# Two-layer modulated block: grouped attention, MLPs and a DFT long convolution

A Trainium2 kernel in raw Bass, and a series of changes to it. Each change is traced through the code, then its result is given.

Weights arrive as 180 packed units; for each, ACT makes a rounded `whi`, DVE the remainder `wlo`, and PE forms the product from three matmuls per chunk with split activations. Each engine runs its own instruction stream and its own `Fori` loops, and the streams are ordered only by semaphores whose counts rise through the run, so waits are written as absolute values such as `u + 1` or `c0 + j + 1`. Layer 0 is attention followed by an MLP in four `quarter` passes; layer 1 is a long convolution through DFT tables followed by the same MLP form. In a quarter, eight units give squared ReLU activations in `ghi` and `glo`, and eight more give partial outputs that ACT copies to `S[:, 8 + j % 2, :]` and DVE adds into `y`. `boundary` normalises, updates the residual `x` and, except in `boundary(3)`, builds the next operand in `hhi` and `hlo`.

## The inputs

The reference program's inputs, by name, type and shape:

~~~text
x: float32 [1, 512, 1024]
c: float32 [1, 1024]
ctx: float32 [1, 256, 1024]
c_ctx: float32 [1024]
ada_w: float32 [2, 1024, 6144]
ada_b: float32 [2, 6144]
norm_g: float32 [2, 4, 1024]
mlp_w1: float32 [2, 1024, 4096]
mlp_w2: float32 [2, 4096, 1024]
ga_w_in: float32 [1, 1024, 1536]
ga_q_gain: float32 [1, 128]
ga_k_gain: float32 [1, 128]
ga_w_out: float32 [1, 1024, 1024]
hy_w_in: float32 [1, 1024, 3072]
hy_conv_w: float32 [1, 3, 3072]
hy_conv_b: float32 [1, 3072]
hy_f_w1: float32 [1, 33, 64]
hy_f_b1: float32 [1, 64]
hy_f_w2: float32 [1, 64, 64]
hy_f_b2: float32 [1, 64]
hy_f_w3: float32 [1, 64, 4096]
hy_f_freq: float32 [1, 2, 64]
hy_skip: float32 [1, 2, 1024]
hy_w_out: float32 [1, 1024, 1024]
ssm_w_in: float32 [0, 1024, 5184]
ssm_conv_w: float32 [0, 3, 3072]
ssm_conv_b: float32 [0, 3072]
ssm_dt_bias: float32 [0, 2, 32]
ssm_a_log: float32 [0, 2, 32]
ssm_d: float32 [0, 32]
ssm_norm_g: float32 [0, 2048]
ssm_w_out: float32 [0, 2048, 1024]
na_w_in: float32 [0, 1024, 3072]
na_rpb: float32 [0, 16, 15, 31]
na_w_out: float32 [0, 1024, 1024]
~~~

## The kernel

This version passes the check below. Parts that the changes do not touch are left out, as marked.

~~~python
import math
from contextlib import ExitStack
import concourse.bass as bass
import concourse.mybir as mybir
import numpy as np
F32 = mybir.dt.float32
F32R = mybir.dt.float32r
ALU = mybir.AluOpType
ACT = mybir.ActivationFunctionType
AX = mybir.AxisListType
P = 128
D = 1024
KC = D // P
NT = 512
NC = 256
NK = NT + NC
KT = NK // P
HD = 128
NH = 8
NKV = 2
GROUP = NH // NKV
QT = NT // P
EPS = 1e-6
FH = 64
NFEAT = 33
GRID_W = 64
QUARTERS = 4
QKV_UNITS = 12
OUT_UNITS = 8
MLP_UNITS = QUARTERS * 16
HY_UNITS = 24
U_QKV = 0
U_OUT0 = U_QKV + QKV_UNITS
U_MLP0 = U_OUT0 + OUT_UNITS
U_HY = U_MLP0 + MLP_UNITS
U_OUT1 = U_HY + HY_UNITS
U_MLP1 = U_OUT1 + OUT_UNITS
UNITS = U_MLP1 + MLP_UNITS
AHEAD = 3
ADA_BATCHES = [16, 32, 16, 24, 8]
ADA_START = [0, 16, 48, 64, 88]
C_G, C_AB, C_QG, C_KG = 0, 64, 160, 161
C_CW, C_CB, C_SK, C_F = 162, 234, 258, 274
NCOLS = 280
CE, CO, SE, SO, CEI, SEI = range(6)
TWO_PI_A = 6.28125
TWO_PI_B = float(np.float32(2 * math.pi - 6.28125))
TWO_PI_C = float(np.float32(2 * math.pi - 6.28125 - TWO_PI_B))
MAGIC = 12582912.0
def build(nc, xT, ctxT, cT, cols, wpack, apack, fw1, fw2, fw3, featsT, decay, tables, consts, ropes, fdram, out):
    with ExitStack() as ctx:
        def sb(name, shape, dt=F32, stack=ctx):
            return stack.enter_context(nc.sbuf_tensor(name, shape, dt))
        def sem(name):
            return ctx.enter_context(nc.semaphore(name))
# ... lines 56 to 64 left out
        S = sb("scratch", [P, 12, NT])
# ... lines 66 to 101 left out
        AB = ctx.enter_context(nc.psum_tensor("bank01", [P, 2, NT], F32))
        B2 = ctx.enter_context(nc.psum_tensor("bank2", [P, NT], F32))
        B3 = ctx.enter_context(nc.psum_tensor("bank3", [P, NT], F32))
        SC = ctx.enter_context(nc.psum_tensor("bank45", [P, 2, NT], F32))
        SD = ctx.enter_context(nc.psum_tensor("bank67", [P, 2, NT], F32))
        SCD = (SC, SD)
# ... lines 108 to 169 left out
        plo_done = sem("plo_done")
        pv_done = sem("pv_done")
        ohi_done = sem("ohi_done")
        olo_done = sem("olo_done")
        relu_done = sem("relu_done")
        g_full = sem("g_full")
        ghi_done = sem("ghi_done")
        g_done = sem("g_done")
        part_done = sem("part_done")
        y_done = sem("y_done")
        y_zero = sem("y_zero")
        u_raw = sem("u_raw")
# ... lines 182 to 202 left out
        FPAIR = ((ghi, glo), (hhi, hlo))
        HF = (fs[:, 8, :], S[:, 4, :])
        FE = (fs[:, 9, :], S[:, 5, :])
        HB = fs[:, 10, :]
        DEC = (fs[:, 11, :], S[:, 9, :])
        JOBS = []
# ... lines 209 to 214 left out
        ROPE = [n for n, job in enumerate(JOBS) if job[3] is not None]
        SCORE = [b[:, :, :].rearrange("p a b -> p (a b)")[:, 0:NK] for b in SCD]
        PROB = [S[:, 2 * n:2 * n + 2, :].rearrange("p a b -> p (a b)")[:, 0:NK] for n in range(2)]
        FP, FP_, FQ, FQ_ = (araw[:, n // 2, n % 2 * NT:(n % 2 + 1) * NT] for n in range(4))
        SPEC = (S[:, 10, :], es[:, 2, :], S[:, 11, :], S[:, 8, :])
        def jobs_of(t):
            return [(n, job) for n, job in enumerate(JOBS) if job[0] == t]
        NQ = NH * QT
        STAGES = [(0, 0), (0, 1), (1, 0), (1, 1)]
        UNITS_V, UNITS_X1, UNITS_X2 = U_HY, U_HY + 8, U_HY + 16
        BETWEEN = [UNITS_V + 4, UNITS_X1, UNITS_X1 + 4, UNITS_X2]
        BOUND = [(0, 1, 0, 2, 0, 24), (0, 3, 1, 0, 1, 0), (1, 1, 1, 2, 1, 24), (1, 3, None, None, None, None)]
        NORMS_BEFORE = 2
        FCOL = {n: C_F + n for n in range(4)}
        def f(ap):
            return ap.bitcast(F32)
        def gcol(l, n, j):
            return gain[:, l, n, j:j + 1]
        def shift(l, t, j, v=0):
            return mods[:, l, t + j, v:v + 1]
        class Own:
            def __init__(self, eng, s):
                self.eng, self.s, self.n = eng, s, 0
            def __call__(self, ins):
                self.n += 1
                ins.then_inc(self.s, 1)
                self.eng.wait_ge(self.s, self.n)
        @block.sync
        def _(sp):
# ... lines 244 to 251 left out
            def load_decay(n):
                q, tt = divmod(n, 4)
                sp.dma_start(DEC[n % 2], decay[q // 2, tt]).then_inc(decay_in[n % 2], 16)
# ... lines 255 to 272 left out
            sp.dma_start(ctxs[:, :, :], ctxT).then_inc(ctx_in, 16)
            with sp.Fori(1, UNITS // 2) as i:
                for s in range(2):
                    sp.wait_ge(hi_done, 2 * i + s - 1)
# ... lines 277 to 284 left out
        def _(pool):
            nc.gpsimd.memset(epst[:, :], EPS).then_inc(eps_set, 1)
            def load_ada(a0, turns):
                with pool.Fori(0, turns) as i:
                    for s in range(2):
                        if a0:
                            pool.wait_ge(ada_done, a0 + 2 * i + s - 1)
                        pool.dma_start(araw[:, s, :], apack[a0 + 2 * i + s]).then_inc(ada_in[s], 16)
# ... lines 293 to 330 left out
        def _(act):
            own = Own(act, own_act)
            A = nc.scalar.activation
            def prep(u, s, r):
                act.wait_ge(raw_in[r], (u - r) * 8 + 16)
                if not isinstance(u, int) or u >= 4:
                    act.wait_ge(unit_done, u - 3)
                A(whi[:, s, :], raw[:, r, :], ACT.Copy).then_inc(hi_done, 1)
            def square_sum(b, src, n, after):
                for j in range(KC):
                    m = b * KC + j
                    after(j)
                    if m >= 2:
                        act.wait_ge(ss_done, m - 1)
                    A(S[:, 10 + j % 2, 0:n], src[:, j, :], ACT.Square).then_inc(sq_done, 1)
            def root(b, dst, n):
                act.wait_ge(ss_done, KC * (b + 1))
                A(dst[:, 0:n], B2[:, 0:n], ACT.Sqrt, scale=1.0 / D, bias=epst[:, 0:1]).then_inc(sd_done, 1)
            def operand_hi(k, hi, l, t, v, buf):
                for j in range(KC):
                    act.wait_ge(ht_done, k * KC + j + 1)
                    A(hi[:, j, :], buf[:, j, :], ACT.Identity, bias=shift(l, t, j, v)).then_inc(hhi_done, 1)
            act.wait_ge(small_in, 96)
            A(ce[:, :, :], cs[:, :, :], ACT.Exp, scale=-1.0).then_inc(silu_e, 1)
            act.wait_ge(table_in, 16)
            A(thi[:, :, :], S[:, 0:6, :], ACT.Copy).then_inc(thi_done, 1)
            for k in range(2):
                act.wait_ge(sin_arg, k + 1)
                A(S[0:FH, 7 + k, :], S[0:FH, 9, :], ACT.Sin).then_inc(sin_done, 1)
            prep(0, 0, 0)
            prep(1, 1, 1)
            for q in range(5):
                for n in range(4 * q, min(4 * q + 4, 16)):
# ... lines 364 to 367 left out
                    act.wait_ge(eo_full, 2 * n + 1)
                    A(hi[:, tt, :], FE[n % 2], ACT.Copy).then_inc(eo_hi, 1)
                    act.wait_ge(eo_full, 2 * n + 2)
                    A(hi[:, 4 + tt, :], HF[n % 2], ACT.Copy).then_inc(eo_hi, 1)
                if q >= 1:
                    for ft in range(2):
                        m = 2 * (q - 1) + ft
                        act.wait_ge(fdft_done, m + 1)
                        if m:
                            act.wait_ge(fout_done, 4 * m)
                        A(S[:, 10, :], SC[:, 1, :], ACT.Copy).then_inc(fodd_done, 1)
                        A(S[:, 11, :], SD[:, 1, :], ACT.Copy).then_inc(fodd_done, 1)
            act.wait_ge(fout_done, 32)
            square_sum(0, ctxs, NC, lambda j: act.wait_ge(ctx_in, 16))
# ... lines 382 to 386 left out
            root(1, S[:, 9, :], NT)
            operand_hi(1, hhi, 0, 0, 0, y)
            prep(2, 2, 0)
            for t in range(QKV_UNITS + 2):
                if t < QKV_UNITS:
                    prep(t + AHEAD, (t + AHEAD) % 4, (t + AHEAD) % 2)
                for n, (_, ps, w, r, key, hi, lo) in jobs_of(t - 2):
                    act.wait_ge(job_full, n + 1)
                    A(hi, S[:, 10 + r % 2, :] if r is not None else S[:, 8 + n % 2, 0:w], ACT.Copy).then_inc(job_hi, 1)
                for n, (_, ps, w, r, key, hi, lo) in jobs_of(t - 1):
                    act.wait_ge(job_ss, n + 1)
                    if n >= 2:
                        act.wait_ge(job_qn, n - 1)
                    A(S[:, 6 + n % 2, 0:w], B2[:, 0:w], ACT.Sqrt, scale=1.0 / HD, bias=epst[:, 0:1]).then_inc(job_sd, 1)
                if t < QKV_UNITS:
                    act.wait_ge(unit_done, t + 1)
                if t < NKV:
                    for half in range(2):
                        ps = SCD[t][:, half, 0:3 * P].rearrange("p (a b) -> p a b", a=3)
                        ins = A(vhi[:, 3 * half:3 * half + 3, t, :], ps, ACT.Copy)
                        if half == 0:
                            own(ins)
                    ins.then_inc(evac_done, 1)
                for i, (n, (_, ps, w, r, key, hi, lo)) in enumerate(jobs_of(t)):
                    if n >= 2:
                        act.wait_ge(job_ss, n - 1)
                    A(S[:, 4 + n % 2, 0:w], ps, ACT.Square).then_inc(job_sq, 1)
                    if n >= 4:
                        act.wait_ge(job_lo, n - 3)
                    ins = A(S[:, n % 4, 0:w], ps, ACT.Copy)
                    if i + 1 < len(jobs_of(t)):
                        own(ins)
                    else:
                        ins.then_inc(evac_done, 1)
            for n in range(NQ + 5):
                m = (n - 6) // 2
                if n >= 6 and n % 2 == 0:
                    act.wait_ge(pv_done, m + 1)
                    A(hhi[:, m // 2, (m % 2) * 2 * P:(m % 2 + 1) * 2 * P],
                      B2[:, (m % 2) * 2 * P:(m % 2 + 1) * 2 * P], ACT.Copy).then_inc(ohi_done, 1)
                if n < NQ:
                    act.wait_ge(nmax_done, n + 1)
                    if n >= 2:
                        act.wait_ge(pt_done, n - 1)
                    A(PROB[n % 2], SCORE[n % 2], ACT.Exp, bias=nmax[:, n % 2:n % 2 + 1],
                      accum_out=rsum[:, n % 2:n % 2 + 1]).then_inc(exp_done, 1)
                m = n - 2
                if 0 <= m < NQ:
                    act.wait_ge(pt_done, m + 1)
                    if m >= 4:
                        act.wait_ge(pv_done, m // 2 - 1)
                    A(phi[:, m // 2 % 2, :, (m % 2) * P:(m % 2 + 1) * P].rearrange("p (a b) c -> p a b c", a=2),
                      AB[:, :, 0:3 * P].rearrange("p a (b c) -> p a b c", b=3), ACT.Copy).then_inc(phi_done, 1)
            act.wait_ge(olo_done, NQ // 2)
            for half in range(2):
                if half:
                    act.wait_ge(tlo_done, 2)
                act.dma_start(es[:, 0:3, :], tables[:, 3 * half:3 * half + 3, :]).then_inc(table2_in, 16)
                act.wait_ge(table2_in, 16 * (half + 1))
                A(t2hi[:, 3 * half:3 * half + 3, :], es[:, 0:3, :], ACT.Copy).then_inc(thi_done, 1)
            def out_units(u0):
                with act.Fori(0, OUT_UNITS // 4) as i:
                    for s in range(4):
                        u = u0 + 4 * i + s
                        prep(u + AHEAD, (s + AHEAD) % 4, (s + AHEAD) % 2)
                        act.wait_ge(unit_done, u + 1)
                        A(S[:, 4 * i + s, :], AB[:, s % 2, :], ACT.Copy).then_inc(evac_done, 1)
            def boundary(b):
                nb = 2 * b + NORMS_BEFORE
                if b % 2 == 0:
                    square_sum(nb, y, NT, lambda j: act.wait_ge(evac_done, (U_MLP0, U_MLP1)[b // 2]))
                else:
                    square_sum(nb, y, NT, lambda j: act.wait_ge(y_done, b // 2 * 32 + 24 + j + 1))
                root(nb, S[:, 8, :], NT)
                if b == 3:
                    return
                square_sum(nb + 1, x, NT, lambda j: act.wait_ge(x_done, b * KC + j + 1))
                root(nb + 1, S[:, 9, :], NT)
                operand_hi(b + 2, hhi, BOUND[b][4], BOUND[b][5], 0, y)
            def quarter(l, q, last=False):
                u0 = (U_MLP0, U_MLP1)[l] + 16 * q
                c0 = l * 32 + 8 * q
                for j in range(8):
                    prep(u0 + j + AHEAD, (j + AHEAD) % 4, (j + AHEAD) % 2)
                    act.wait_ge(unit_done, u0 + j + 1)
                    if j < 2:
                        act.wait_ge(y_done, c0)
                        act.wait_ge(g_done, c0)
                    else:
                        act.wait_ge(g_done, c0 + j - 1)
                    A(S[:, 8 + j % 2, :], AB[:, j % 2, :], ACT.Relu).then_inc(evac_done, 1)
                    act.wait_ge(evac_done, u0 + j + 1)
                    A(S[:, 10 + j % 2, :], S[:, 8 + j % 2, :], ACT.Square).then_inc(g_full, 1)
                    act.wait_ge(g_full, c0 + j + 1)
                    A(ghi[:, j, :], S[:, 10 + j % 2, :], ACT.Copy).then_inc(ghi_done, 1)
                for j in range(8):
                    u = u0 + 8 + j
                    if not last or u + AHEAD < UNITS:
                        prep(u + AHEAD, (j + AHEAD) % 4, (j + AHEAD) % 2)
                    act.wait_ge(unit_done, u + 1)
                    if j >= 2:
                        act.wait_ge(y_done, c0 + j - 1)
                    A(S[:, 8 + j % 2, :], AB[:, j % 2, :], ACT.Copy).then_inc(evac_done, 1)
            out_units(U_OUT0)
            boundary(0)
            with act.Fori(0, QUARTERS) as q:
                quarter(0, q)
            boundary(1)
            def hy_unit(n):
                u = U_HY + n
                act.wait_ge(unit_done, u + 1)
                if n:
                    act.wait_ge(tap_done, n)
                centre = y[:, n, :] if n < KC else es[:, 1, :]
                own(A(centre, AB[:, n % 2, :], ACT.Identity, scale=col[:, C_CW + 24 + n:C_CW + 25 + n],
                      bias=col[:, C_CB + n:C_CB + n + 1]))
                A(es[:, 0, :], AB[:, n % 2, :], ACT.Copy).then_inc(evac_done, 1)
            def hy_prep(n):
                u = U_HY + n + AHEAD
                prep(u, u % 4, u % 2)
            for n in range(4):
                hy_prep(n)
                hy_unit(n)
            for k, (o, c) in enumerate(STAGES):
                for tt in range(4):
                    act.wait_ge(zt_done, 4 * k + tt + 1)
                    A(zhi[:, tt, :], SCD[tt // 2][:, tt % 2, :], ACT.Copy).then_inc(zhi_done, 1)
                for i in range(4):
                    j = 4 * c + i
                    A(y[:, j, :], y[:, j, :], ACT.Copy,
                      scale=col[:, C_SK + 8 * o + j:C_SK + 8 * o + j + 1]).then_inc(skip_done, 1)
                for s in range(4):
                    n = 4 * (k + 1) + s
                    m = 2 * k + s // 2
                    hy_prep(n)
                    if s % 2 == 0:
                        act.wait_ge(dft_done, m + 1)
                        if m:
                            act.wait_ge(spec_lo, 4 * m)
                        A(S[:, 9, :], SC[:, 1, :], ACT.Copy).then_inc(odd_done, 1)
                        A(S[:, 10, :], SD[:, 1, :], ACT.Copy).then_inc(odd_done, 1)
                    else:
                        for e in range(4):
                            act.wait_ge(spec_full, 4 * m + e + 1)
                            A(ghi[:, 2 * e + s // 2, :], SPEC[e], ACT.Copy).then_inc(spec_hi, 1)
                    hy_unit(n)
            for n in range(20, 24):
                hy_prep(n)
                hy_unit(n)
            for j in range(KC):
                act.wait_ge(tap_done, 24 if j >= 4 else 20)
                act.wait_ge(unit_done, U_HY + 24)
                A(ghi[:, j, :], y[:, j, :], ACT.Copy).then_inc(z3_hi, 1)
            act.wait_ge(z3_lo, KC)
            out_units(U_OUT1)
            boundary(2)
            with act.Fori(0, QUARTERS - 1) as q:
                quarter(1, q)
            quarter(1, QUARTERS - 1, last=True)
            boundary(3)
        @block.vector
        def _(dve):
            own = Own(dve, own_dve)
            TT = nc.vector.tensor_tensor
            STT = nc.vector.scalar_tensor_tensor
            TS = nc.vector.tensor_scalar
            def prep(u, s, r):
                dve.wait_ge(hi_done, u + 1)
                TT(wlo[:, s, :], raw[:, r, :], f(whi[:, s, :]), ALU.subtract).then_inc(lo_done, 1)
            def inverse_root(nb, dst, w):
                dve.wait_ge(sd_done, nb + 1)
                nc.vector.reciprocal(dst[:, 0:w], dst[:, 0:w]).then_inc(rs_done, 1)
                dve.wait_ge(rs_done, nb + 1)
            def operand(k, src, buf, rs, gains, hi, lo, l, t, v):
                w = hi.shape[2]
                def lo_part(j):
                    dve.wait_ge(hhi_done, k * KC + j + 1)
                    STT(lo[:, j, :], buf[:, j, :], shift(l, t, j, v), f(hi[:, j, :]), ALU.add,
                        ALU.subtract).then_inc(h_done, 1)
                for j in range(KC):
                    STT(buf[:, j, :], src[:, j, :], gains[:, j:j + 1], rs[:, 0:w], ALU.mult,
                        ALU.mult).then_inc(ht_done, 1)
                    if j:
                        lo_part(j - 1)
                lo_part(KC - 1)
# ... lines 572 to 579 left out
                def scaled(dst, m, g, v=0):
                    return STT(dst, mods[:, l, 8 * m:8 * m + 8, v], 1.0, col[:, C_G + 8 * g:C_G + 8 * g + 8], ALU.add, ALU.mult)
                def gated(dst, m, g):
                    return TT(dst, mods[:, l, 8 * m:8 * m + 8, 0], col[:, C_G + 8 * g:C_G + 8 * g + 8], ALU.mult)
                if b == 0:
                    own(scaled(gainc[:, :], 1, 0, 1))
                    last = scaled(gain[:, 0, 0, :], 1, 0)
                elif b == 1:
                    own(gated(gain[:, 0, 1, :], 2, 1))
                    own(scaled(gain[:, 0, 2, :], 4, 2))
                    last = gated(gain[:, 0, 3, :], 5, 3)
                elif b == 2:
                    last = scaled(gain[:, 1, 0, :], 1, 4)
                elif b == 3:
                    own(gated(gain[:, 1, 1, :], 2, 5))
                    last = scaled(gain[:, 1, 2, :], 4, 6)
                else:
                    last = gated(gain[:, 1, 3, :], 5, 7)
                last.then_inc(mod_done, 1)
                dve.wait_ge(mod_done, b + 1)
            dve.wait_ge(silu_e, 1)
            own(nc.vector.tensor_scalar_add(ce[:, :, :], ce[:, :, :], 1.0))
            own(nc.vector.reciprocal(ce[:, :, :], ce[:, :, :]))
            TT(ce[:, :, :], ce[:, :, :], cs[:, :, :], ALU.mult).then_inc(silu_done, 1)
            nc.vector.tensor_scalar_mul(qg[:, :], col[:, C_QG:C_QG + 1], HD ** -0.5)
            dve.wait_ge(thi_done, 1)
            TT(tlo[:, :, :], S[:, 0:6, :], f(thi[:, :, :]), ALU.subtract).then_inc(tlo_done, 1)
            arg, turns = S[0:FH, 9, :], S[0:FH, 11, :]
            for k in range(2):
                dve.wait_ge(fmlp_done, k + 1)
                if k:
                    dve.wait_ge(sin_done, 1)
                own(TS(arg, B2[0:FH, :], col[0:FH, FCOL[k]:FCOL[k] + 1], col[0:FH, FCOL[2 + k]:FCOL[2 + k] + 1],
                       ALU.add, ALU.mult))
                own(TS(turns, arg, 1.0 / (2 * math.pi), MAGIC, ALU.mult, ALU.add))
                own(nc.vector.tensor_scalar_add(turns, turns, -MAGIC))
                for part in (TWO_PI_A, TWO_PI_B, TWO_PI_C):
                    own(STT(arg, turns, -part, arg, ALU.mult, ALU.add))
                TS(arg, arg, 3.1415925, -3.1415925, ALU.min, ALU.max).then_inc(sin_arg, 1)
            prep(0, 0, 0)
            prep(1, 1, 1)
            def eo_los(n):
                q, tt = divmod(n, 4)
                hi, lo = FPAIR[q % 2]
                dve.wait_ge(eo_hi, 2 * n + 2)
                TT(lo[:, tt, :], FE[n % 2], f(hi[:, tt, :]), ALU.subtract).then_inc(eo_lo, 1)
                TT(lo[:, 4 + tt, :], HF[n % 2], f(hi[:, 4 + tt, :]), ALU.subtract).then_inc(eo_lo, 1)
            for q in range(5):
                for n in range(4 * q, min(4 * q + 4, 16)):
                    tt = n % 4
                    dve.wait_ge(gen_done, n + 1)
                    dve.wait_ge(decay_in[n % 2], 16 * (n // 2 + 1))
                    if n >= 2:
                        dve.wait_ge(eo_lo, 2 * n - 2)
                    own(TT(HF[n % 2], AB[:, 0, :], DEC[n % 2], ALU.mult))
# ... lines 635 to 661 left out
            dve.wait_ge(filt_out, 8 * 16)
            operand(1, x, y, S[:, 9, :], gain[:, 0, 0, :], hhi, hlo, 0, 0, 0)
            prep(2, 2, 0)
            for t in range(QKV_UNITS + 2):
                if t < QKV_UNITS:
                    prep(t + AHEAD, (t + AHEAD) % 4, (t + AHEAD) % 2)
                if t < NKV:
                    dve.wait_ge(evac_done, t + 1)
# ... lines 670 to 673 left out
                for n, (_, ps, w, r, key, hi, lo) in jobs_of(t - 2):
                    if r is not None:
                        dve.wait_ge(rope_in, 16)
                        dve.wait_ge(job_rot, r + 1)
# ... lines 678 to 698 left out
            def o_lo(m):
                dve.wait_ge(ohi_done, m + 1)
                cols_ = slice((m % 2) * 2 * P, (m % 2 + 1) * 2 * P)
                TT(hlo[:, m // 2, cols_], B2[:, cols_], f(hhi[:, m // 2, cols_]), ALU.subtract).then_inc(olo_done, 1)
            for n in range(NQ + 5):
                m = n - 3
                if 0 <= m < NQ:
                    dve.wait_ge(phi_done, m + 1)
                    for half in range(2):
                        at = slice(3 * half, 3 * half + 3)
                        TT(plo[:, m // 2 % 2, at, (m % 2) * P:(m % 2 + 1) * P],
                           AB[:, half, 0:3 * P].rearrange("p (b c) -> p b c", b=3),
                           f(phi[:, m // 2 % 2, at, (m % 2) * P:(m % 2 + 1) * P]), ALU.subtract).then_inc(plo_done, 1)
                if n < NQ:
                    dve.wait_ge(score_done, n + 1)
                    if n >= 2:
# ... lines 715 to 717 left out
                m = n - 1
                if 0 <= m < NQ:
                    dve.wait_ge(exp_done, m + 1)
                    if m >= 2:
# ... lines 722 to 731 left out
            def preps(u0, groups):
                with dve.Fori(0, groups) as i:
                    for s in range(4):
                        prep(u0 + 4 * i + s + AHEAD, (s + AHEAD) % 4, (s + AHEAD) % 2)
            def boundary(b):
                nb = 2 * b + NORMS_BEFORE
                lg, ng, lo_, no_, ls, ts = BOUND[b]
                inverse_root(nb, S[:, 8, :], NT)
                for j in range(KC):
                    own(STT(y[:, j, :], y[:, j, :], gcol(lg, ng, j), S[:, 8, :], ALU.mult, ALU.mult))
                    TT(x[:, j, :], x[:, j, :], y[:, j, :], ALU.add).then_inc(x_done, 1)
                if b == 3:
                    return
                inverse_root(nb + 1, S[:, 9, :], NT)
                dve.wait_ge(x_done, KC * (b + 1))
                operand(b + 2, x, y, S[:, 9, :], gain[:, lo_, no_, :], hhi, hlo, ls, ts, 0)
                modulation(b + 2)
            def quarter(l, q, last=False):
                u0 = (U_MLP0, U_MLP1)[l] + 16 * q
                c0 = l * 32 + 8 * q
                for j in range(8):
                    prep(u0 + j + AHEAD, (j + AHEAD) % 4, (j + AHEAD) % 2)
                    dve.wait_ge(ghi_done, c0 + j + 1)
                    TT(glo[:, j, :], S[:, 10 + j % 2, :], f(ghi[:, j, :]), ALU.subtract).then_inc(g_done, 1)
                for j in range(8):
                    u = u0 + 8 + j
                    if not last or u + AHEAD < UNITS:
                        prep(u + AHEAD, (j + AHEAD) % 4, (j + AHEAD) % 2)
                    dve.wait_ge(evac_done, u + 1)
                    if j == 0:
                        dve.wait_ge(y_zero, l + 1)
                        dve.wait_ge(y_done, c0)
                    TT(y[:, j, :], y[:, j, :], S[:, 8 + j % 2, :], ALU.add).then_inc(y_done, 1)
            preps(U_OUT0, OUT_UNITS // 4)
            boundary(0)
            with dve.Fori(0, QUARTERS) as q:
                quarter(0, q)
            boundary(1)
            def hy_prep(n):
                u = U_HY + n + AHEAD
                prep(u, u % 4, u % 2)
            def hy_unit(n):
                dve.wait_ge(evac_done, U_HY + n + 1)
                dst = y[:, n, :] if n < KC else es[:, 1, :]
                own(STT(dst[:, 1:NT], es[:, 0, 0:NT - 1], col[:, C_CW + n:C_CW + n + 1], dst[:, 1:NT],
                        ALU.mult, ALU.add))
                ins = STT(dst[:, 0:NT - 1], es[:, 0, 1:NT], col[:, C_CW + 48 + n:C_CW + 49 + n], dst[:, 0:NT - 1],
                          ALU.mult, ALU.add)
                if n >= KC:
                    own(ins)
                    ins = TT(y[:, n % KC, :], y[:, n % KC, :], dst, ALU.mult)
                ins.then_inc(tap_done, 1)
            def spectrum_a(m):
                dve.wait_ge(odd_done, 2 * m + 2)
                if m:
                    dve.wait_ge(spec_lo, 4 * m)
                c, c_, s, s_, e2, e3 = S[:, 8, :], S[:, 9, :], S[:, 10, :], S[:, 11, :], es[:, 2, :], es[:, 3, :]
                own(TT(c, SC[:, 0, :], c_, ALU.add))
                own(TT(c_, SC[:, 0, :], c_, ALU.subtract))
                own(TT(s_, s, SD[:, 0, :], ALU.subtract))
                TT(s, SD[:, 0, :], s, ALU.add).then_inc(spec_free, 1)
                dve.wait_ge(filt_in, 16 * (m + 1))
                dve.wait_ge(spec_free, m + 1)
# ... lines 795 to 822 left out
            for k, (o, c) in enumerate(STAGES):
# ... lines 824 to 830 left out
                for i in range(4):
# ... lines 832 to 834 left out
                    v = y[:, j, :].rearrange("p (m two) -> p two m", two=2)
                    STT(v, (B2, B3)[i % 2][:, :].rearrange("p (two m) -> p two m", two=2), 1.0 / 512, v,
                        ALU.mult, ALU.add).then_inc(conv_done, 1)
                dve.wait_ge(conv_done, 4 * k + 4)
# ... lines 839 to 845 left out
            boundary(2)
            with dve.Fori(0, QUARTERS - 1) as q:
                quarter(1, q)
            quarter(1, QUARTERS - 1, last=True)
            boundary(3)
        @block.tensor
        def _(pe):
            mm = nc.tensor.matmul
            def mm3(o, lh, ll, rh, rl, first, last):
                mm(o, lh, rh, start=first, stop=False)
                mm(o, lh, rl, start=False, stop=False)
                return mm(o, ll, rh, start=False, stop=last)
            def unit_ready(u):
                pe.wait_ge(hi_done, u + 1)
                pe.wait_ge(lo_done, u + 1)
                if not isinstance(u, int) or u >= 2:
                    pe.wait_ge(evac_done, u - 1)
            def unit(u, s, o, hi, lo, chunk_ready=None):
                unit_ready(u)
                for k in range(KC):
                    if chunk_ready:
                        chunk_ready(k)
                    w = slice(k * P, (k + 1) * P)
                    ins = mm3(o, whi[:, s, w], wlo[:, s, w], hi[:, k, :], lo[:, k, :], k == 0, k == KC - 1)
                return ins
            def ada(a):
                pe.wait_ge(ada_in[a % 2], 16 * (a // 2 + 1))
                at = 96 * (a // 48) + 2 * (a % 48)
                for k in range(KC):
                    ins = mm(B3[:, at:at + 2], araw[:, a % 2, k * P:(k + 1) * P], ce[:, k, :],
                             start=k == 0, stop=k == KC - 1)
                ins.then_inc(ada_done, 1)
            def add_squares(nb, j, w):
                pe.wait_ge(sq_done, nb * KC + j + 1)
                if j == 0 and nb:
                    pe.wait_ge(sd_done, nb)
                mm(B2[:, 0:w], ones, S[:, 10 + j % 2, 0:w], start=j == 0, stop=j == KC - 1).then_inc(ss_done, 1)
            pe.wait_ge(small_in, 96)
            mm(B2[0:FH, :], S[0:NFEAT, 10, 0:FH], S[0:NFEAT, 6, :], start=True, stop=True).then_inc(fmlp_done, 1)
            pe.wait_ge(sin_done, 1)
            mm(B2[0:FH, :], S[0:FH, 10, FH:2 * FH], S[0:FH, 7, :], start=True, stop=True).then_inc(fmlp_done, 1)
            pe.wait_ge(sin_done, 2)
            pe.wait_ge(w3_in, 16)
# ... lines 889 to 918 left out
            for t in range(QKV_UNITS + 2):
                if t < NKV:
                    unit_ready(t)
                    for kt in range(KT):
                        th, tl = (hhi, hlo) if kt < NT // P else (chi, clo)
                        at = (kt if kt < NT // P else kt - NT // P) * P
                        for k in range(KC):
# ... lines 926 to 931 left out
                elif t < 2 * NKV:
                    g = t - NKV
                    pe.wait_ge(vlo_done, 2 * g + 2)
                    unit(t, t % 4, SCD[g][:, 0, :], hhi, hlo)
                    unit(t, t % 4, SCD[g][:, 1, 0:NC], chi, clo).then_inc(unit_done, 1)
                elif t < QKV_UNITS:
                    unit(t, t % 4, AB[:, t % 2, :], hhi, hlo).then_inc(unit_done, 1)
                for n, (_, ps, w, r, key, hi, lo) in jobs_of(t - 2):
                    if r is not None:
                        pe.wait_ge(job_qn, n + 1)
                        if r:
                            pe.wait_ge(job_sin, r)
                        mm(B3[:, :], rotm, S[:, 8 + n % 2, :], start=True, stop=True).then_inc(job_rot, 1)
                for n, (_, ps, w, r, key, hi, lo) in jobs_of(t - 1):
                    pe.wait_ge(job_sq, n + 1)
                    if n:
                        pe.wait_ge(job_sd, n)
                    mm(B2[:, 0:w], ones, S[:, 4 + n % 2, 0:w], start=True, stop=True).then_inc(job_ss, 1)
            def prob_values(m):
                pe.wait_ge(plo_done, 4 * m + 4)
                if m:
                    pe.wait_ge(olo_done, m)
                g = m // 2 // GROUP
                for kt in range(KT):
                    ins = mm3(B2[:, (m % 2) * 2 * P:(m % 2 + 1) * 2 * P], vhi[:, kt, g, :], vlo[:, kt, g, :],
                              phi[:, m % 2, kt, :], plo[:, m % 2, kt, :], kt == 0, kt == KT - 1)
                ins.then_inc(pv_done, 1)
            for n in range(NQ + 4):
                if n < NQ:
                    h, qt = divmod(n, QT)
                    g = h // GROUP
# ... lines 963 to 969 left out
                m = n - 2
                if 0 <= m < NQ:
                    pe.wait_ge(p_done, m + 1)
                    if m:
# ... lines 974 to 982 left out
            def boundary(b):
                nb = 2 * b + NORMS_BEFORE
                for j in range(KC):
                    add_squares(nb, j, NT)
                if b == 3:
                    return
                a, n = ADA_START[b + 2], ADA_BATCHES[b + 2]
                pe.wait_ge(mod_done, b + 2)
                for j in range(KC):
                    add_squares(nb + 1, j, NT)
                    ada(a + j)
                for j in range(KC, n):
                    ada(a + j)
            def out_units(u0, hi, lo, ready):
                with pe.Fori(0, OUT_UNITS // 4) as i:
                    for s in range(4):
                        unit(u0 + 4 * i + s, s, AB[:, s % 2, :], hi, lo,
                             ready if s == 0 else None).then_inc(unit_done, 1)
            def quarter(l, q):
                u0 = (U_MLP0, U_MLP1)[l] + 16 * q
                c0 = l * 32 + 8 * q
                for j in range(8):
                    unit(u0 + j, j % 4, AB[:, j % 2, :], hhi, hlo,
                         (lambda k: pe.wait_ge(h_done, (2 + 2 * l) * KC + k + 1)) if j == 0 else None
                         ).then_inc(unit_done, 1)
                for j in range(8):
                    unit(u0 + 8 + j, j % 4, AB[:, j % 2, :], ghi, glo,
                         (lambda k: pe.wait_ge(g_done, c0 + k + 1)) if j == 0 else None).then_inc(unit_done, 1)
            pe.wait_ge(plo_done, 2 * NQ)
            out_units(U_OUT0, hhi, hlo, lambda k: pe.wait_ge(olo_done, NQ // 2))
            boundary(0)
            with pe.Fori(0, QUARTERS) as q:
                quarter(0, q)
            boundary(1)
            def hy_unit(n):
                u = U_HY + n
                unit(u, u % 4, AB[:, n % 2, :], hhi, hlo,
                     (lambda k: pe.wait_ge(h_done, 3 * KC + k + 1)) if n == 0 else None).then_inc(unit_done, 1)
            for n in range(4):
                hy_unit(n)
            for k, (o, c) in enumerate(STAGES):
# ... lines 1024 to 1051 left out
                for i in range(4):
                    if 4 * k + i >= 2:
                        pe.wait_ge(conv_done, 4 * k + i - 1)
                    bank = (B2, B3)[i % 2]
                    w = slice(i * P, (i + 1) * P)
                    for half, terms in enumerate((((0, CEI), (3, SEI)), ((1, CO), (2, SO)))):
# ... lines 1058 to 1067 left out
            boundary(2)
            with pe.Fori(0, QUARTERS) as q:
                quarter(1, q)
            boundary(3)
def even_first(n):
    return np.concatenate([np.arange(0, n, 2), np.arange(1, n, 2)])
def shape_tables():
# ... lines 1075 to 1077 left out
    for o in range(P):
        quarter, r = divmod(o, q)
        rot[(quarter ^ 1) * q + r, o] = -1.0 if quarter % 2 == 0 else 1.0
    consts = np.stack([np.eye(P, dtype=f32), np.ones((P, P), f32), rot], axis=1)
# ... lines 1082 to 1104 left out
def units_of(w):
    n = w.shape[1] // P
    return w.reshape(KC, P, n, P).transpose(2, 1, 0, 3).reshape(n, P, D)
def kernel(**inputs):
# ... lines 1109 to 1112 left out
    def mlp_units(l):
        w1, w2 = a["mlp_w1"][l], a["mlp_w2"][l]
        parts = []
        for q in range(QUARTERS):
            parts += [units_of(w1[:, q * D:(q + 1) * D]), units_of(w2[q * D:(q + 1) * D])]
        return parts
# ... lines 1119 to 1122 left out
    def chunks(v):
        return v.reshape(-1, P).T
# ... lines 1125 to 1146 left out
    args = [nc.dram_tensor(f"in_{k}", v.shape, F32, kind="ExternalInput").ap() for k, v in arrays.items()]
    args.append(nc.dram_tensor("spectra", [8, P, 4, NT], F32, kind="Internal").ap())
    args.append(nc.dram_tensor("outT", [KC, P, NT], F32, kind="ExternalOutput").ap())
# ... lines 1150 to 1154 left out
~~~

## The check

Each version is built for the chip and then run in the instruction-level simulator with its race detector on. The run must end, and the outputs must be finite and agree with the reference within bounds. A version can fail by a data race (a PSUM bank conflict among them), a semaphore race, a deadlock, NaN or inf, wrong values, a read of memory that it has not written, or a refusal by the build. The simulator fills memory that was never written with NaN and refuses most reads of bytes that still belong to an earlier tile.

## Change 1, to the kernel above

~~~diff
--- before.py
+++ after.py
@@ -470,8 +470,9 @@
                     prep(u0 + j + AHEAD, (j + AHEAD) % 4, (j + AHEAD) % 2)
                     act.wait_ge(unit_done, u0 + j + 1)
                     if j < 2:
-                        act.wait_ge(y_done, c0)
-                        act.wait_ge(g_done, c0)
+                        if not isinstance(c0, int) or c0:
+                            act.wait_ge(y_done, c0)
+                            act.wait_ge(g_done, c0)
                     else:
                         act.wait_ge(g_done, c0 + j - 1)
                     A(S[:, 8 + j % 2, :], AB[:, j % 2, :], ACT.Relu).then_inc(evac_done, 1)
@@ -760,11 +761,13 @@
                     dve.wait_ge(evac_done, u + 1)
                     if j == 0:
                         dve.wait_ge(y_zero, l + 1)
-                        dve.wait_ge(y_done, c0)
+                        if not isinstance(c0, int) or c0:
+                            dve.wait_ge(y_done, c0)
                     TT(y[:, j, :], y[:, j, :], S[:, 8 + j % 2, :], ALU.add).then_inc(y_done, 1)
             preps(U_OUT0, OUT_UNITS // 4)
             boundary(0)
-            with dve.Fori(0, QUARTERS) as q:
+            quarter(0, 0)
+            with dve.Fori(1, QUARTERS) as q:
                 quarter(0, q)
             boundary(1)
             def hy_prep(n):
~~~

The change peels the first layer-0 quarter out of the DVE loop and skips the `y_done` and `g_done` waits on ACT and DVE wherever `c0` is the Python integer 0. Two things are to be checked: whether the DVE adds into `y` in the peeled quarter are ordered after the zeroing of `y` by `y_zero` alone, and whether DVE's increments of `lo_done`, `g_done` and `y_done` still match the ACT and PE loops.

In the second half of `quarter(0, 0)` the first add into `y` stands behind `dve.wait_ge(evac_done, u + 1)` and `dve.wait_ge(y_zero, l + 1)`, which for `l` = 0 waits for 1. The other seven adds follow on the same queue, which the Trainium skill's PSUM page calls strict FIFO. The skipped line would ask for `y_done` >= 0, which every count meets, so no order goes with it. In the loop `c0` is a run-time value, the waits for 8, 16 and 24 are emitted, and the peeled quarter's eight adds supply the first 8. `y_zero` carries the order and is kept.

Each layer-0 DVE `quarter` makes 16 `prep` calls, 8 `g_done` and 8 `y_done` increments. With `U_MLP0` = 20 the peeled call preps units 23 to 38 and the loop 39 to 86: 64, 32 and 32 in all, which four trips on PE and ACT consume. ACT's `c0` comes from its `Fori`, so its guard emits both waits. `quarter` never calls `own`, so tracing the body twice shifts no Python-side count.

Verdict: it passes the check.

Result: the version passed the check.

## Change 2, to the kernel above

~~~diff
--- before.py
+++ after.py
@@ -437,6 +437,10 @@
                         act.wait_ge(pv_done, m // 2 - 1)
                     A(phi[:, m // 2 % 2, :, (m % 2) * P:(m % 2 + 1) * P].rearrange("p (a b) c -> p a b c", a=2),
                       AB[:, :, 0:3 * P].rearrange("p a (b c) -> p a b c", b=3), ACT.Copy).then_inc(phi_done, 1)
+            act.wait_ge(pv_done, NQ // 2)
+            m = NQ // 2 - 1
+            A(hhi[:, m // 2, (m % 2) * 2 * P:(m % 2 + 1) * 2 * P],
+              B2[:, (m % 2) * 2 * P:(m % 2 + 1) * 2 * P], ACT.Copy).then_inc(ohi_done, 1)
             act.wait_ge(olo_done, NQ // 2)
             for half in range(2):
                 if half:
@@ -604,6 +608,8 @@
             nc.vector.tensor_scalar_mul(qg[:, :], col[:, C_QG:C_QG + 1], HD ** -0.5)
             dve.wait_ge(thi_done, 1)
             TT(tlo[:, :, :], S[:, 0:6, :], f(thi[:, :, :]), ALU.subtract).then_inc(tlo_done, 1)
+            prep(0, 0, 0)
+            prep(1, 1, 1)
             arg, turns = S[0:FH, 9, :], S[0:FH, 11, :]
             for k in range(2):
                 dve.wait_ge(fmlp_done, k + 1)
~~~

The change adds, after ACT's attention loop, a copy from `B2` to `hhi` that increments `ohi_done`, and adds `prep(0, 0, 0)` and `prep(1, 1, 1)` on DVE before the `sin_arg` loop. Two things are to be checked: whether `ohi_done` rises exactly once for each `m` that `o_lo` consumes, and whether ACT can raise `hi_done` to 2 without needing a `sin_arg` that DVE signals after those `prep` calls.

In ACT's loop `for n in range(NQ + 5)`, `NQ` is 32 and the copy runs for even `n` from 6 to 36, so `m` takes 0 to 15. Those 16 increments serve `o_lo(0)` to `o_lo(15)`, each waiting for `ohi_done` >= `m + 1`. The added copy is a seventeenth. It rewrites `hhi[:, 7, 256:512]` behind `pv_done` >= 16 only, while `o_lo(15)` is free to read those columns once `ohi_done` is 16. That is an unordered write, but it lies in the attention phase.

At start-up DVE passes `dve.wait_ge(thi_done, 1)` and reaches the added `prep(0, 0, 0)`, which waits for `hi_done` >= 1. Only ACT's `prep` raises `hi_done`, and its first call stands after ACT's two waits `act.wait_ge(sin_arg, k + 1)`. The first `sin_arg` increment is DVE's `TS(arg, arg, 3.1415925, ...)`, behind the added `prep`.

So DVE waits with `hi_done` at 0, ACT waits for `sin_arg` >= 1 with `sin_arg` at 0, and each needed increment lies behind the other engine's wait. The circle closes before attention begins.

Verdict: it deadlocks.

Result: the version deadlocked.

~~~text
DeadlockException: Deadlock detected!
simulate(): machine quiescent with 30 timeline(s) still parked — deadlock:
  core 0 I-2286: parked on SemWait { wait: SyncWait { sync_type: semaphore, id: 116, ant_name: Some("hi_done"), wait_mode: sem_ge_imm, wait_value: Some(1), wait_reg: None }, receive_overhead_ns: 7 }
  core 0 I-2288: parked on DeviceAcquire { device: Engine { engine: DVE, component: WAIT_STAGE }, role: OTHER, parts: DeviceParts { mask: 65535, mode: 0 } }
  core 0 I-2290: parked on DeviceAcquire { device: Engine { engine: DVE, component: WAIT_STAGE }, role: OTHER, parts: DeviceParts { mask: 65535, mode: 0 } }
  core 0 I-2292: parked on DeviceAcquire { device: Engine { engine: DVE, component: WAIT_STAGE }, role: OTHER, parts: DeviceParts { mask: 65535, mode: 0 } }
[cut]
~~~

## Change 3, on top of change 1

~~~diff
--- before.py
+++ after.py
@@ -470,9 +470,8 @@
                     prep(u0 + j + AHEAD, (j + AHEAD) % 4, (j + AHEAD) % 2)
                     act.wait_ge(unit_done, u0 + j + 1)
                     if j < 2:
-                        if not isinstance(c0, int) or c0:
-                            act.wait_ge(y_done, c0)
-                            act.wait_ge(g_done, c0)
+                        act.wait_ge(y_done, c0)
+                        act.wait_ge(g_done, c0)
                     else:
                         act.wait_ge(g_done, c0 + j - 1)
                     A(S[:, 8 + j % 2, :], AB[:, j % 2, :], ACT.Relu).then_inc(evac_done, 1)
@@ -490,7 +489,8 @@
                     A(S[:, 8 + j % 2, :], AB[:, j % 2, :], ACT.Copy).then_inc(evac_done, 1)
             out_units(U_OUT0)
             boundary(0)
-            with act.Fori(0, QUARTERS) as q:
+            quarter(0, 0)
+            with act.Fori(1, QUARTERS) as q:
                 quarter(0, q)
             boundary(1)
             def hy_unit(n):
~~~

The change removes the guard around ACT's `y_done` and `g_done` waits in `quarter` and peels the first layer-0 quarter out of the ACT loop. Two things are to be checked: whether `act.wait_ge` on `y_done` and `g_done` is accepted with the Python integer 0 as its value, and whether the peeled quarter and `Fori(1, QUARTERS)` together give the `hi_done`, `evac_done` and `ghi_done` counts that PE and DVE expect.

`wait_ge` takes literals, as `act.wait_ge(small_in, 96)` shows, and tests for greater or equal. In the version it starts from, ACT's first trip already runs these two waits with the run-time value 0. In this kernel `then_inc` only raises a count, so a literal 0 is met at once. What protects `S[:, 8, :]` and `S[:, 9, :]` from the first Relu writes is ACT's own `operand_hi(2, ...)`, which waits for `ht_done` up to 24. That follows DVE's last read of `S[:, 9, :]`, and the reads of `S[:, 8, :]` were each awaited earlier through `own`.

One ACT `quarter` raises `hi_done` by 16, `evac_done` by 16 and `ghi_done` by 8. The peeled call preps units 23 to 38 and carries `evac_done` from 20 to 36; the three trips prep 39 to 86 and carry it to 84. `ghi_done` stands at 32 after them. PE waits for `hi_done` at `u + 1` and `evac_done` at `u - 1`, DVE for `ghi_done` at `c0 + j + 1`. These are absolute values over the same units, so every one is reached in turn.

Verdict: it passes the check.

Result: the version passed the check.

## Change 4, on top of change 1

~~~diff
--- before.py
+++ after.py
@@ -490,7 +490,8 @@
                     A(S[:, 8 + j % 2, :], AB[:, j % 2, :], ACT.Copy).then_inc(evac_done, 1)
             out_units(U_OUT0)
             boundary(0)
-            with act.Fori(0, QUARTERS) as q:
+            quarter(0, 0)
+            with act.Fori(1, QUARTERS) as q:
                 quarter(0, q)
             boundary(1)
             def hy_unit(n):
~~~

The change peels the first layer-0 quarter out of the ACT loop, so that the existing guard omits that quarter's `y_done` and `g_done` waits. Two things are to be checked: whether the first writes to `S[:, 8 + j % 2, :]` there remain ordered after the DVE reads in `boundary(0)`, and whether every unit index, buffer slot and `wait_ge` value computed from integers in `quarter(0, 0)` equals its loop counterpart.

In DVE's `boundary(0)`, `S[:, 8, :]` is read by eight `STT` instructions wrapped in `own`, so DVE awaits the completion of each. `S[:, 9, :]` is read afterwards by `operand(2, ...)`, whose eight `STT` instructions into `buf` raise `ht_done` from 16 to 24 as they complete. ACT's `operand_hi(2, ...)`, ahead of `quarter(0, 0)`, waits for `ht_done` 17 to 24. ACT therefore reaches its first Relu with both reads finished. The omitted waits would ask for `y_done` >= 0 and `g_done` >= 0, which order nothing.

With `q` = 0, `u0` is 20 and the preps cover units 23 to 38. Unit 23 uses slot `(0 + 3) % 4` = 3 = 23 % 4 and raw buffer 1, and waits for `raw_in[1]` >= 22 * 8 + 16 = 192, twelve loads of 16. The integer `u` is above 4, so the `unit_done` wait stays. `evac_done` waits run from 21 and `g_full` waits from 1 to 8. `Fori(1, QUARTERS)` continues at `u0` = 36 and `c0` = 8, so `hi_done`, `evac_done` and `ghi_done` still grow by 64, 64 and 32.

Verdict: it passes the check.

Result: the version passed the check.
